# Two-layer modulated transformer: gated FFN with convolution, pooling and attention mixing

A Trainium2 kernel in Tile, and a series of changes to it. Each change is traced through the code, then its result is given.

The kernel runs two layers, each an FFN, a mixing block (convolution, pooling, windowed attention with a context stream) and a second FFN, on 512 tokens plus 256 context tokens. The FFN, `w_in` and `w_out` weights arrive as units of 1024 columns through "stg" tiles and are split by ScalarE and VectorE into a high and a low half in "hl" tiles, and most products on TensorE are sums of three partial products in PSUM banks. `w_next` consumes the units in the order that `init_stream` lists, which is the order in which `_weights` packs them on the host, except that each layer's eight `w_out` units are passed twice. Under `manual_schedule`, `defer` places side work such as softmax steps, norms and pooling on an event clock that `adv` advances with the matmul columns, and `flush` runs an event early where its result is needed. Tiles of a tag share that tag's slots, and tracked reads and writes of the tiles order the engines.

## The inputs

The reference program's inputs, by name, type and shape:

~~~text
x: float32 [1, 512, 1024]
c: float32 [1, 1024]
ctx: float32 [1, 256, 1024]
c_ctx: float32 [1024]
w_mod: float32 [2, 1024, 9216]
b_mod: float32 [2, 9216]
norm_g: float32 [2, 3, 1024]
ffn_w_in: float32 [2, 2, 1024, 5632]
ffn_w_out: float32 [2, 2, 2816, 1024]
w_in: float32 [2, 1024, 2560]
conv_w: float32 [2, 3, 256]
pool_w: float32 [2, 4, 64, 64]
pool_scale: float32 [2, 256]
rpb: float32 [2, 8, 15, 31]
w_out: float32 [2, 1024, 1024]
final_g: float32 [1024]
~~~

## The kernel

This version passes the check below.

~~~python
import heapq
import numpy as np
import concourse.bass as bass
from concourse import mybir
F32 = mybir.dt.float32
F32R = mybir.dt.float32r
AF = mybir.ActivationFunctionType
OP = mybir.AluOpType
AX = mybir.AxisListType
PSUM = bass.MemoryType.PSUM
DRAM = bass.MemoryType.DRAM
P = 128
D = 1024
KT = 8
NX = 512
NCTX = 256
T = NX + NCTX
NF = 22
DEPTH = 2
EPS = 1e-6
CHUNKS = [[0, 1]] + [list(range(2 + 4 * i, 6 + 4 * i)) for i in range(5)]
UNIT = 1024
FFN_UNITS = 66
MIX_UNITS = 20
LAYER_UNITS = 2 * FFN_UNITS + MIX_UNITS + 8
MIX_TILES = [None, 8, 12, 4, 0, 9, 13, 2, 6, None, 10, 14, 5, 1, 11, 15, 3, 7]
X, C = (0, 512, 0), (512, 256, 1)
XA, XB = (0, 256, 0), (256, 256, 0)
C_C, C_B, C_G, C_FG, C_CW, C_PS, C_PW = 0, 16, 160, 208, 216, 228, 232
NPAR = 232 + 512
K_ID, K_MASK, K_INV, K_EDGE = 0, 128, 224, 226
NCONST = 226 + 32
def flat(ap):
    return ap.rearrange("p a c -> p (a c)")
class Builder:
    NSTG, NHL, NG, NWM = 3, 6, 6, 3
    def __init__(self, tc, nc, ins, out):
        self.tc, self.nc, self.ins, self.out = tc, nc, ins, out
        self.cnt = 0
        self.t = self.base = 0.0
        self.events = []
        self.busy = False
        self.ready = set()
        self.sqs = {}
        self.sq_rest = None
        self.mod_done = set()
    def nm(self, s):
        self.cnt += 1
        return f"{s}_{self.cnt}"
    def bank(self):
        return self.psum.tile([P, 512], F32, tag="b", name=self.nm("b"))
    def tmp(self):
        return self.work.tile([P, 512], F32, tag="tmp", name=self.nm("tmp"))
    def small(self, n):
        return self.pers.tile([P, n], F32, tag="small", bufs=16, name=self.nm("sm"))
    def mixt(self, shape, tag, bufs, dt=F32):
        return self.mix.tile(shape, dt, tag=tag, bufs=bufs, name=self.nm(tag))
    def defer(self, us, fn, tag=None):
        self.cnt += 1
        heapq.heappush(self.events, (max(self.t, self.base) + us, self.cnt, tag, fn))
    def take(self, e):
        self.busy, busy = True, self.busy
        self.base, base = e[0], self.base
        e[3]()
        self.base, self.busy = base, busy
    def adv(self, cols):
        self.t += cols / 2400.0
        while not self.busy and self.events and self.events[0][0] <= self.t:
            self.take(heapq.heappop(self.events))
    def flush(self, until, *tags):
        while not until():
            e = min(x for x in self.events if x[2] in tags)
            self.events.remove(e)
            heapq.heapify(self.events)
            self.take(e)
    def flush_tag(self, tag, *more):
        self.flush(lambda: all(e[2] != tag for e in self.events), tag, *more)
    def flush_all(self):
        while self.events:
            self.take(heapq.heappop(self.events))
    def init_stream(self):
        order = []
        for l in range(DEPTH):
            b = l * LAYER_UNITS
            order += range(b, b + FFN_UNITS + MIX_UNITS)
            wo = list(range(b + FFN_UNITS + MIX_UNITS, b + FFN_UNITS + MIX_UNITS + 8))
            order += wo + wo
            order += range(b + FFN_UNITS + MIX_UNITS + 8, b + LAYER_UNITS)
        self.order = order
        self.w_dma = self.w_split = self.w_used = self.w_base = 0
        self.stg, self.hl, self.w_low = {}, {}, {}
    def w_load(self, upto):
        while self.w_dma < min(upto, len(self.order)):
            t = self.pers.tile([P, UNIT], F32, tag="stg", bufs=self.NSTG, name=self.nm("stg"))
            self.nc.sync.dma_start(t, self.ins["w"][self.order[self.w_dma]])
            self.stg[self.w_dma] = t
            self.w_dma += 1
    def w_prep(self, upto):
        while self.w_split < min(upto, len(self.order)):
            u = self.w_split
            self.w_load(u + 1)
            t = self.pers.tile([P, 2, 8, P], F32R, tag="hl", bufs=self.NHL, name=self.nm("hl"))
            self.nc.scalar.copy(flat(t[:, 0]), self.stg[u])
            self.hl[u] = self.w_low[u] = t
            self.w_split += 1
            self.defer(1.2, lambda u=u: self.w_rest(u), "low")
    def w_rest(self, u):
        if u in self.w_low:
            t = self.w_low.pop(u)
            self.nc.vector.tensor_tensor(flat(t[:, 1]), self.stg.pop(u), flat(t[:, 0]).bitcast(F32), OP.subtract)
            self.defer(1.0, lambda: self.w_load(u + 1 + self.NSTG), "load")
    def w_next(self, more=False):
        if not more:
            self.w_base = self.w_used
        u = self.w_used
        self.w_prep(max(self.w_base + self.NHL - 1, u + 1))
        for i in sorted(self.w_low):
            if i <= u:
                self.w_rest(i)
        self.w_used += 1
        return self.hl.pop(u)
    def w_free(self):
        self.w_base += 1
        self.w_prep(self.w_base + self.NHL - 1)
    def mm(self, w, b, xs, first, last):
        mm = self.nc.tensor.matmul
        whi, wlo = w[:, 0, b, :], w[:, 1, b, :]
        for o, hi, lo in xs:
            mm(o, whi, hi, start=first, stop=False)
            mm(o, whi, lo, start=False, stop=False)
        for o, hi, lo in xs:
            mm(o, wlo, hi, start=False, stop=last)
        self.adv(3 * sum(x[1].shape[-1] for x in xs))
    def mm3(self, o, a, b, first=True, last=True):
        mm = self.nc.tensor.matmul
        mm(o, a[0], b[0], start=first, stop=False)
        mm(o, a[0], b[1], start=False, stop=False)
        mm(o, a[1], b[0], start=False, stop=last)
        n = 1
        for d in b[0].shape[1:]:
            n *= d
        self.adv(3 * n)
    def transposes(self, ps, srcs):
        for i, a in enumerate(srcs):
            self.nc.tensor.transpose(ps[:, i * P:(i + 1) * P], a, self.ident)
        self.adv(260 * len(srcs))
    def split(self, hi, lo, src, wait=1.0, tag="split", after=None):
        self.nc.scalar.copy(hi, src)
        def low():
            self.nc.vector.tensor_tensor(lo, src, hi.bitcast(F32), OP.subtract)
            if after is not None:
                after()
        self.defer(wait, low, tag)
    def mod_put(self, l, c0, n, v, src):
        nc = self.nc
        dst = self.M[l][:, v, c0:c0 + n]
        b = C_B + l * 72 + c0
        slot = c0 // 8
        nc.vector.tensor_tensor(dst, src, self.par[:, b:b + n], OP.add)
        if slot % 3 == 1:
            g = C_G + (l * 3 + slot // 3) * 8 + c0 % 8
            nc.vector.scalar_tensor_tensor(out=dst, in0=dst, scalar=1.0, in1=self.par[:, g:g + n], op0=OP.add, op1=OP.mult)
        elif slot in (2, 8):
            nc.vector.tensor_scalar(dst, dst, 0.5, None, OP.mult)
        self.mod_done.add((l, c0))
    def mod_add(self, acc, k, src):
        for v in range(2):
            sc = self.sc[:, 2 * k + v: 2 * k + v + 1]
            if k == 0:
                self.nc.vector.tensor_scalar(acc[:, v], src, sc, None, OP.mult)
            else:
                self.nc.vector.scalar_tensor_tensor(out=acc[:, v], in0=src, scalar=sc, in1=acc[:, v], op0=OP.mult, op1=OP.add)
    def mod_fold(self, l, c0, n, acc):
        for v in range(2):
            ps = self.bank()
            self.transposes(ps, [acc[:, v, b * P:(b + 1) * P] for b in range(n)])
            r = self.small(4)[:, :n]
            self.nc.vector.tensor_reduce(r, ps[:, :n * P].rearrange("p (b c) -> p b c", b=n), axis=AX.X, op=OP.add)
            self.mod_put(l, c0, n, v, r)
    def mod_acc(self, n):
        return self.wm_pool.tile([P, 2, n * P], F32, tag="acc", bufs=1, name=self.nm("acc"))
    def mod_load(self, l, cb, kh):
        t = self.wm_pool.tile([P, 4, 512], F32, tag="wm", bufs=self.NWM, name=self.nm("wm"))
        self.nc.sync.dma_start(t, self.ins["wm"][l, cb, kh])
        return t
    def mod_chain(self, blocks, step=1.5, wait=8.0):
        if not blocks:
            return
        nxt = {}
        def block(i, w):
            l, cb = blocks[i]
            acc = self.mod_acc(4)
            more = i + 1 < len(blocks)
            def add(k):
                self.mod_add(acc, k, w[k // 4][:, k % 4, :])
                if k == 4 and more:
                    nxt[0] = self.mod_load(*blocks[i + 1], 0)
            def fold():
                self.mod_fold(l, cb * 4, 4, acc)
                if more:
                    nxt[1] = self.mod_load(*blocks[i + 1], 1)
                    w2 = dict(nxt)
                    self.defer(1.0, lambda: block(i + 1, w2), "mod")
            for k in range(KT):
                self.defer(k * step, lambda k=k: add(k), "mod")
            self.defer(KT * step + 3.0, fold, "mod")
        w = {kh: self.mod_load(*blocks[0], kh) for kh in range(2)}
        self.defer(wait, lambda: block(0, w), "mod")
    def mcol(self, l, v, slot, k):
        self.flush(lambda: any((l, slot * 8 + k - j) in self.mod_done for j in range(k % 4 + 1)), "mod")
        return self.M[l][:, v, slot * 8 + k: slot * 8 + k + 1]
    def sq_add(self, st, k):
        nc = self.nc
        c0, n, _ = st
        xs = self.x[k][:, c0:c0 + n]
        if k == 0:
            a = self.sqs[st] = self.work.tile([P, 512], F32, tag="sqs", bufs=2, name=self.nm("sqs"))
            nc.scalar.activation(a[:, :n], xs, AF.Square)
            return
        a = self.sqs[st]
        sq = self.tmp()
        nc.scalar.activation(sq[:, :n], xs, AF.Square)
        self.sq_flush()
        self.sq_rest = lambda: nc.vector.tensor_tensor(a[:, :n], a[:, :n], sq[:, :n], OP.add)
    def sq_flush(self):
        if self.sq_rest is not None:
            self.sq_rest()
            self.sq_rest = None
    def rstd(self, st):
        nc = self.nc
        nb = st[1] // P
        self.sq_flush()
        a = self.sqs.pop(st)
        ps = self.bank()
        self.transposes(ps, [a[:, b * P:(b + 1) * P] for b in range(nb)])
        ms, r, t = (self.small(4)[:, :nb] for _ in range(3))
        nc.vector.tensor_reduce(ms, ps[:, :nb * P].rearrange("p (b c) -> p b c", b=nb), axis=AX.X, op=OP.add)
        nc.vector.tensor_scalar(ms, ms, 1.0 / D, EPS, OP.mult, OP.add)
        nc.scalar.activation(t, ms, AF.Sqrt)
        nc.vector.reciprocal(r, t)
        nc.vector.tensor_tensor(t, r, r, OP.mult)
        nc.vector.tensor_tensor(t, t, ms, OP.mult)
        nc.vector.tensor_scalar(t, t, -0.5, 1.5, OP.mult, OP.add)
        nc.vector.tensor_tensor(r, r, t, OP.mult)
        return r
    def spread(self, st, r):
        bc = self.bank()
        self.transposes(bc, [r[:, b:b + 1].broadcast_to([P, P]) for b in range(st[1] // P)])
        return bc
    def norm_tile(self, l, i, st, bc, k):
        nc = self.nc
        c0, n, v = st
        a, sh = self.mcol(l, v, 3 * i + 1, k), self.mcol(l, v, 3 * i, k)
        t, hf = self.tmp()[:, :n], self.tmp()[:, :n]
        hi, lo = self.hhi[k][:, c0:c0 + n], self.hlo[k][:, c0:c0 + n]
        nc.vector.tensor_tensor(t, self.x[k][:, c0:c0 + n], bc[:, :n], OP.mult)
        nc.scalar.activation(hi, t, AF.Identity, bias=sh, scale=a)
        nc.gpsimd.tensor_scalar(hf, t, a, sh, OP.mult, OP.add)
        def rest():
            nc.vector.tensor_tensor(lo, hf, hi.bitcast(F32), OP.subtract)
            self.ready.add((st, k))
        return rest
    def with_rstd(self, st, then, wait):
        tag = ("norm", st)
        def first():
            r = self.rstd(st)
            self.defer(2.3, lambda: then(self.spread(st, r)), tag)
        self.defer(wait, first, tag)
    def norm(self, l, i, st, wait):
        self.ready -= {(st, k) for k in range(KT)}
        tag = ("norm", st)
        def tiles(bc, k, rest):
            more = self.norm_tile(l, i, st, bc, k) if k < KT else None
            if rest is not None:
                rest()
            if k < KT:
                self.defer(1.3 * st[1] / 512 if k else 0.0, lambda: tiles(bc, k + 1, more), tag)
        self.with_rstd(st, lambda bc: tiles(bc, 0, None), wait)
    def h(self, st, k):
        self.flush(lambda: (st, k) in self.ready, ("norm", st))
        c = slice(st[0], st[0] + st[1])
        return self.hhi[k][:, c], self.hlo[k][:, c]
    def gemm_group(self, st, tiles, ks, wof, src):
        ps = {t: self.bank()[:, :st[1]] for t in tiles}
        for ki, k in enumerate(ks):
            hi, lo = src(k)
            for t in tiles:
                w, b = wof(t, k)
                self.mm(w, b, [(ps[t], hi, lo)], ki == 0, ki == len(ks) - 1)
        return ps
    def gemm_last(self, l, slot, streams, ks, wget, src, then, skip=0, free=0):
        for si, st in enumerate(streams):
            for gr in ((0, 1, 2, 3), (4,), (5,), (6,), (7,)) if si == 0 else ((n,) for n in range(8)):
                if si == 0 and gr[0] < skip:
                    continue
                ps = self.gemm_group(st, gr, ks, wget(gr), lambda k: src(st, k))
                for n in gr:
                    self.x_update(l, slot, st, n, ps[n])
                    self.sq_add(st, n)
                if free and si == len(streams) - 1 and gr[-1] % free == free - 1:
                    self.w_free()
            then(st, self.W1 if si == 0 else self.W2)
    def x_update(self, l, slot, st, n, ps):
        c0, w, v = st
        xs = self.x[n][:, c0:c0 + w]
        self.nc.vector.scalar_tensor_tensor(out=xs, in0=ps, scalar=self.mcol(l, v, slot, n), in1=xs, op0=OP.mult, op1=OP.add)
    def gate(self, f, a_ps, b_ps, c0, n):
        nc = self.nc
        s = self.tmp()[:, :n]
        g = self.g[f]
        hi, lo = g[:, 0, c0:c0 + n], g[:, 1, c0:c0 + n]
        nc.scalar.activation(s, a_ps, AF.Silu)
        def prod():
            nc.vector.tensor_tensor(s, s, b_ps, OP.mult)
            self.defer(0.7, high, "gate")
        def high():
            nc.scalar.copy(hi, s)
            self.defer(0.7, low, "gate")
        def low():
            nc.vector.tensor_tensor(lo, s, hi.bitcast(F32), OP.subtract)
            self.g_cols[f] += n
        self.defer(0.6, prod, "gate")
    def joined(self, streams):
        return (X, C if C in streams else None)
    def ffn_in(self, f, streams):
        wa, wb = self.w_next(), self.w_next(True)
        _, part = self.joined(streams)
        bx = [self.bank() for _ in range(2)]
        bc = self.bank() if part else None
        for w, wt in enumerate((wa, wb)):
            for k in range(KT):
                xs = [(bx[w], self.hhi[k][:, :512], self.hlo[k][:, :512])]
                if part:
                    xs.append((bc[:, w * 256:(w + 1) * 256], self.hhi[k][:, 512:], self.hlo[k][:, 512:]))
                self.mm(wt, k, xs, k == 0, k == KT - 1)
        self.gate(f, bx[0], bx[1], 0, 512)
        if part:
            self.gate(f, bc[:, :256], bc[:, 256:], 512, 256)
    def ffn_in_first(self, fs, streams):
        ws = {}
        for f in fs:
            for w in (0, 1):
                ws[(f, w)] = self.w_next(len(ws) > 0)
        for st in streams:
            ps = self.gemm_group(st, list(ws), range(KT), lambda t, k: (ws[t], k), lambda k: self.h(st, k))
            for f in fs:
                self.gate(f, ps[(f, 0)], ps[(f, 1)], st[0], st[1])
    def ffn_out(self, l, slot, fs, streams, then=None):
        npu = 8 // len(fs)
        ws = []
        total = sum(s[1] for s in streams)
        def wof(n, f):
            if n // npu == len(ws):
                ws.append(self.w_next(then is not None and len(ws) > 0))
            return ws[n // npu], (n % npu) * len(fs) + fs.index(f)
        def src(st, f):
            self.flush(lambda: self.g_cols[f] == total, "gate")
            c = slice(st[0], st[0] + st[1])
            return self.g[f][:, 0, c], self.g[f][:, 1, c]
        if then is not None:
            self.gemm_last(l, slot, streams, fs, lambda gr: wof, src, then, free=npu)
            return
        full, part = self.joined(streams)
        for n in range(8):
            bx = self.bank()
            if part and n % 2 == 0:
                bc = self.bank()
            for fi, f in enumerate(fs):
                w, b = wof(n, f)
                xs = [(bx, *src(full, f))]
                if part:
                    xs.append((bc[:, n % 2 * 256:n % 2 * 256 + 256], *src(part, f)))
                self.mm(w, b, xs, fi == 0, fi == len(fs) - 1)
            self.x_update(l, slot, full, n, bx)
            if part and n % 2 == 1:
                for m in (n - 1, n):
                    self.x_update(l, slot, part, m, bc[:, m % 2 * 256:m % 2 * 256 + 256])
    def ffn(self, l, s, streams, mods, then, start=None):
        slot = 2 if s == 0 else 8
        self.g, self.g_cols = {}, dict.fromkeys(range(NF), 0)
        name = f"{l}{s}"
        with self.tc.tile_pool(name="wm" + name, bufs=1, reuse_waits="tile") as self.wm_pool, \
                self.tc.tile_pool(name="g" + name, bufs=1, reuse_waits="tile") as self.gpool:
            if start is not None:
                start()
            else:
                self.mod_chain(mods)
            pending = None
            for ci, fs in enumerate(CHUNKS):
                for f in fs:
                    self.g[f] = self.gpool.tile([P, 2, T], F32R, tag="g", bufs=self.NG, name=self.nm("g"))
                if ci == 0:
                    self.ffn_in_first(fs, streams)
                else:
                    for i, f in enumerate(fs):
                        self.ffn_in(f, streams)
                        if i == (1 if start is not None and ci == 1 else 0):
                            self.ffn_out(l, slot, pending, streams)
                pending = fs
            self.flush_tag("mod")
            self.ffn_out(l, slot, pending, streams, then)
    def project(self, w, streams, step=None):
        pieces = [(st, self.bank()[:, :st[1]]) for st in streams]
        for k in range(KT):
            self.mm(w, k, [(ps, *self.h(st, k)) for st, ps in pieces], k == 0, k == KT - 1)
            if step is not None:
                step(k)
        return pieces
    def values(self, half, w, tiles):
        nc = self.nc
        st = X if tiles[0] < 4 else C
        bs = [self.bank()[:, :256] for _ in tiles]
        for k in range(KT):
            self.h(st, k)
            wt = w[k // 4]
            ws = [flat(wt[:, i])[:, k % 4 * 256:k % 4 * 256 + 256] for i in range(2)]
            for t, o in zip(tiles, bs):
                c = slice(t * P, t * P + P)
                self.mm3(o, (self.hhi[k][:, c], self.hlo[k][:, c]), ws, k == 0, k == KT - 1)
        for b in range(0, len(tiles), 2):
            sb = self.tmp()
            for i in range(2):
                nc.scalar.copy(sb[:, i * 256:(i + 1) * 256], bs[b + i])
            rows = self.vd[tiles[b] * P:(tiles[b] + 2) * P, half * 256:(half + 1) * 256]
            nc.scalar.dma_start(rows.rearrange("(t p) n -> p t n", p=P), sb.rearrange("p (t n) -> p t n", t=2))
    def values_load(self, g):
        nc = self.nc
        vf = self.mixt([P, 10, P], "vf", 1)
        cols = slice(g * P, (g + 1) * P)
        rc = self.vd[0:512, cols].rearrange("(r c) n -> r c n", c=64)
        def load():
            for j in range(4):
                c = (0, 8, 24, 32)[j]
                for rg in range(2):
                    nc.scalar.dma_start(vf[:, 2 * j + rg, :], rc[4 * rg:4 * rg + 4, c:c + 32, :])
            nc.scalar.dma_start(vf[:, 8:10, :], self.vd[512:768, cols].rearrange("(t p) n -> p t n", p=P))
        self.defer(4.0 if g % 2 == 0 else 0.0, load, "attend")
        return vf
    def tables(self, l, g):
        es = []
        src = self.rpbd[l]
        for h in range(2):
            e = self.mixt([P, 512], "E", 2)
            ap = bass.AP(tensor=src.tensor, offset=src.offset + (2 * g + h) * 24 * 1024 + 7 * 64 + 15,
                         ap=[[1024 - 64, 8], [1024 - 1, 16], [1, 496]])
            self.nc.sync.dma_start(e[:, :496], ap)
            es.append(e.rearrange("p (r c) -> p r c", r=8))
        return es
    def qk(self, which, w, streams, dst):
        sc = 0.125 if which == "q" else 1.0
        for st, ps in self.project(w, streams):
            c = slice(st[0], st[0] + st[1])
            hi, lo = dst[0][:, c], dst[1][:, c]
            if which == "q":
                q = self.tmp()[:, :st[1]]
                if st is X:
                    self.nc.scalar.activation(q.rearrange("p (j r c) -> p r j c", j=4, r=8), ps.rearrange("p (r j c) -> p r j c", r=8, j=4),
                                              AF.Copy, scale=sc)
                else:
                    self.nc.scalar.activation(q, ps, AF.Copy, scale=sc)
                ps = q
            self.split(hi, lo, ps, tag="qk")
    def attend(self, l, g, kinds, step, vf, E):
        nc = self.nc
        q, k = self.q, self.k
        items = [(kind, h) for kind in kinds for h in range(2)]
        st, pts = {}, {}
        vhl = []
        def load_v():
            vhl.append(self.mixt([P, 2, 10, P], "vhl", 1, F32R))
            self.split(vhl[0][:, 0], vhl[0][:, 1], vf, 1.5, "attend")
        def scores(i):
            kind, h = items[i]
            r = slice(64 * h, 64 * h + 64)
            s = self.bank()
            if kind < 4:
                b0 = (0, 8, 24, 32)[kind]
                parts = [(lambda t: t[r, P * kind:P * kind + P],
                          lambda t: t[r, 0:512].rearrange("p (r c) -> p r c", c=64)[:, :, b0:b0 + 32]),
                         (lambda t: t[r, P * kind:P * kind + P], lambda t: t[r, 512:768])]
            else:
                parts = [(lambda t, u=u: t[r, 512 + u * P:512 + (u + 1) * P], lambda t: t[r, 512:768]) for u in range(2)]
            for j, (qf, kf) in enumerate(parts):
                self.mm3(s[:, j * 256:(j + 1) * 256], [qf(t) for t in q], [kf(t) for t in k])
            st[i] = s
        def soft(i):
            kind, h = items[i]
            s = st[i]
            p = self.mixt([P, 512], "p", self.NPB)
            m, nm, sm = self.small(2), self.small(2), self.small(2)
            if kind < 4:
                bt = self.mixt([P, 8, 32], "bt", 2)
                o, mk = (16, 8, 8, 0)[kind], (0, 1, 1, 2)[kind]
                mask = self.con[:, K_MASK + 32 * mk:K_MASK + 32 * mk + 32].unsqueeze(1).broadcast_to([P, 8, 32])
                nc.gpsimd.tensor_tensor(bt, E[h][:, :, o:o + 32], mask, OP.add)
                sl = self.mixt([P, 256], "sl", 2)
                nc.vector.tensor_reduce(m[:, 1:2], s[:, 256:512], axis=AX.X, op=OP.max)
                nc.vector.tensor_tensor_reduce(out=sl, in0=s[:, 0:256], in1=flat(bt), scale=1.0,
                                               scalar=m[:, 1:2], op0=OP.add, op1=OP.max, accum_out=m[:, 0:1])
                nc.vector.tensor_scalar(nm[:, 0:1], m[:, 0:1], -1.0, None, OP.mult)
                nc.scalar.activation(p[:, 0:256], sl, AF.Exp, bias=nm[:, 0:1], accum_out=sm[:, 0:1])
                nc.scalar.activation(p[:, 256:512], s[:, 256:512], AF.Exp, bias=nm[:, 0:1], accum_out=sm[:, 1:2])
            else:
                nc.vector.tensor_reduce(nm, s.rearrange("p (u c) -> p u c", u=2), axis=AX.X, op=OP.max, negate=True)
                for u in range(2):
                    c = slice(u * 256, (u + 1) * 256)
                    nc.scalar.activation(p[:, c], s[:, c], AF.Exp, bias=nm[:, u:u + 1], accum_out=sm[:, u:u + 1])
            st[i] = (p, sm)
        def scale(i):
            kind, h = items[i]
            p, sm = st[i]
            m = self.small(2)
            if kind < 4:
                nc.vector.tensor_tensor(m[:, 1:2], sm[:, 0:1], sm[:, 1:2], OP.add)
                nc.vector.reciprocal(m[:, 0:1], m[:, 1:2])
                nc.vector.tensor_scalar(p, p, m[:, 0:1], None, OP.mult)
            else:
                nc.vector.reciprocal(m, sm)
                for u in range(2):
                    c = slice(u * 256, (u + 1) * 256)
                    nc.vector.tensor_scalar(p[:, c], p[:, c], m[:, u:u + 1], None, OP.mult)
            st[i] = p
        def flip(i):
            kind, h = items[i]
            p = st.pop(i)
            ps = self.bank()
            self.transposes(ps, [p[:, c * P:(c + 1) * P] for c in range(4)])
            if h == 0:
                pts[i // 2] = self.mixt([P, 2, 4, 2, P], "pt", 2, F32R)
            pt = pts[i // 2]
            if kind < 4:
                src = ps.rearrange("p (c n) -> p c n", c=4)
                hi, lo = pt[:, 0, :, h, :], pt[:, 1, :, h, :]
            else:
                src = ps.rearrange("p (u c n) -> p c u n", u=2, c=2)
                v = pt.rearrange("p s (c hh) u n -> p s c hh u n", c=2)
                hi, lo = v[:, 0, :, h], v[:, 1, :, h]
            self.defer(0.5, lambda: self.split(hi, lo, src, 0.8, "attend"), "attend")
        def apply(j):
            kind = items[2 * j][0]
            pt = pts.pop(j)
            o = self.bank()
            v = vhl[0]
            y = self.y_tile(4 + g)
            if kind < 4:
                for c in range(4):
                    t = 2 * kind + c if c < 2 else 6 + c
                    self.mm3(o[:, :256], (v[:, 0, t], v[:, 1, t]), [flat(pt[:, i, c]) for i in range(2)], c == 0, c == 3)
                for h in range(2):
                    r = slice(64 * h, 64 * h + 64)
                    nc.scalar.copy(y[r, 0:512].rearrange("p (r c) -> p r c", c=64)[:, :, 16 * kind:16 * kind + 16],
                                   o[r, h * P:(h + 1) * P].rearrange("p (r c) -> p r c", c=16))
            else:
                pv = pt.rearrange("p s (c hh) u n -> p s c (hh u n)", c=2)
                for c in range(2):
                    self.mm3(o, (v[:, 0, 8 + c], v[:, 1, 8 + c]), [pv[:, i, c] for i in range(2)], c == 0, c == 1)
                for h in range(2):
                    r = slice(64 * h, 64 * h + 64)
                    nc.scalar.copy(y[r, 512:768], o[r, h * 256:(h + 1) * 256])
        def begin(i):
            scores(i)
            self.defer(0.7, lambda: soft(i), "attend")
            self.defer(self.L1, lambda: scale(i), "attend")
            self.defer(self.L2, lambda: fold(i), "attend")
        def fold(i):
            flip(i)
            if i % 2 == 1:
                self.defer(self.L3, lambda: apply(i // 2), "attend")
        self.defer(self.LV if g % 2 == 0 else 0.0, load_v, "attend")
        for i in range(len(items)):
            self.defer(0.5 + i * step, lambda i=i: begin(i), "scores")
    def conv_in(self, streams):
        nc = self.nc
        z = self.mixt([P, 772], "z", 2)
        for c in (0, 513, 770):
            nc.vector.memset(z[:, c:c + 1], 0.0)
        for st, ps in self.project(self.w_next(), streams):
            p = 1 if st is X else 514
            nc.scalar.copy(z[:, p:p + st[1]], ps)
        for st, ps in self.project(self.w_next(), streams):
            p = 1 if st is X else 514
            nc.vector.tensor_tensor(z[:, p:p + st[1]], z[:, p:p + st[1]], ps, OP.mult)
        self.z = z
    def conv_out(self, l, j, streams):
        nc = self.nc
        z = self.z
        cw = [self.par[:, C_CW + (l * 2 + j) * 3 + i:C_CW + (l * 2 + j) * 3 + i + 1] for i in range(3)]
        n = 769 if len(streams) == 2 else 512
        u = self.mixt([P, 772], "z", 2)
        nc.vector.tensor_scalar(u[:, 1:1 + n], z[:, 1:1 + n], cw[1], None, OP.mult)
        for i in (0, 2):
            nc.vector.scalar_tensor_tensor(out=u[:, 1:1 + n], in0=z[:, i:i + n], scalar=cw[i], in1=u[:, 1:1 + n], op0=OP.mult, op1=OP.add)
        for st, ps in self.project(self.w_next(), streams):
            p = 1 if st is X else 514
            nc.vector.tensor_tensor(self.y_tile(j)[:, st[0]:st[0] + st[1]], u[:, p:p + st[1]], ps, OP.mult)
    def pool(self, l, j, streams, step=None):
        nc = self.nc
        inv = self.con[:, K_INV + j:K_INV + j + 1]
        edge = self.con[:, K_EDGE + 16 * j:K_EDGE + 16 * j + 16]
        pw = self.par[:, C_PW + (l * 2 + j) * P:C_PW + (l * 2 + j + 1) * P]
        psc = self.par[:, C_PS + l * 2 + j:C_PS + l * 2 + j + 1]
        def begin(st, ps):
            c0, n, _ = st
            W = n + 24
            a, b = (self.mixt([P, 544], "pl", 2) for _ in range(2))
            v = self.tmp()[:, :n]
            nc.vector.memset(a[:, 0:12], 0.0)
            nc.vector.memset(a[:, 12 + n:W], 0.0)
            nc.scalar.copy(a[:, 12:12 + n], ps)
            nc.scalar.copy(v, ps)
            tt, tc = nc.vector.tensor_tensor, nc.vector.tensor_copy
            lower, upper = slice(0, 64), slice(64, 128)
            steps = [lambda: tt(b[:, 1:W], a[:, 0:W - 1], a[:, 1:W], OP.add)]
            d = 1
            if j == 1:
                steps += [lambda: tt(a[:, 2:W - 1], b[:, 1:W - 2], b[:, 3:W], OP.add),
                          lambda: tt(b[:, 4:W - 3], a[:, 2:W - 5], a[:, 6:W - 1], OP.add)]
                d = 4
            def ends():
                tt(a[:, 12:20], a[:, 12:20], edge[:, 0:8], OP.mult)
                tt(a[:, 4 + n:12 + n], a[:, 4 + n:12 + n], edge[:, 8:16], OP.mult)
            def less():
                nc.vector.scalar_tensor_tensor(out=v, in0=a[:, 12:12 + n], scalar=inv, in1=v, op0=OP.mult, op1=OP.subtract)
            def last():
                o = self.bank()
                nc.tensor.matmul(o[:, :n], pw, v, start=True, stop=True)
                self.adv(4 * n)
                nc.scalar.activation(self.y_tile(2 + j)[:, c0:c0 + n], o[:, :n], AF.Copy, scale=psc)
            steps += [lambda: tc(a[lower, 12:12 + n], b[lower, 12:12 + n]),
                      lambda: tt(a[upper, 12:12 + n], b[upper, 12 - d:12 - d + n], b[upper, 12 + d:12 + d + n], OP.add),
                      ends, less]
            for i, f in enumerate(steps):
                self.defer(1.2 + i * 1.2, f, "pool")
            self.defer(2.5 + len(steps) * 1.2, last, "pool")
        for i, (st, ps) in enumerate(self.project(self.w_next(), streams, step)):
            self.defer(0.3 + 12.0 * i, lambda st=st, ps=ps: begin(st, ps), "pool")
    def mixing(self, l, want):
        nc = self.nc
        both = len(want) == 2
        step = self.STEP[0 if both else 1]
        kinds = [0, 1, 2, 3, 4] if both else [0, 1, 2, 3]
        cols = T if both else NX
        self.vd = self.dram.tile([T, 512], F32, tag="vd", name=self.nm("vd"))
        qt = lambda n: [self.mixt([P, T], f"{n}{i}", 1, F32R) for i in range(2)]
        vf = {}
        for g in range(4):
            if g == 0:
                wv = [self.w_next(), self.w_next(True)]
                self.values(0, wv, (0, 1, 2, 3))
                E = self.tables(l, 0)
                self.q, self.k = qt("q"), qt("k")
                wq, wk = self.w_next(True), self.w_next(True)
                self.qk("q", wq, [X], self.q)
                self.qk("k", wk, [X], self.k)
                self.values(0, wv, (4, 5))
                vf[0] = self.values_load(0)
                if both:
                    self.qk("q", wq, [C], self.q)
                self.qk("k", wk, [C], self.k)
                self.y = {}
                for i, k in enumerate((4, 0, 5, 6, 2, 7, 1, 3)):
                    self.defer(i * 3.0, lambda k=k: self.park(k, cols), "park")
                self.flush_tag("qk")
            else:
                if g == 2:
                    wv = [self.w_next(), self.w_next(True)]
                    self.values(1, wv, (0, 1, 2, 3))
                    self.values(1, wv, (4, 5))
                w = self.w_next()
                pieces = []
                self.flush_tag("scores", "attend")
                E = self.tables(l, g)
                vf[g] = self.values_load(g)
                q, k = qt("q"), qt("k")
                self.qk("q", w, want, q)
                self.qk("k", self.w_next(), [X, C], k)
                self.flush_tag("qk")
                self.flush_tag("attend")
                self.q, self.k = q, k
            self.attend(l, g, kinds, step, vf[g], E)
            if g % 2 == 0:
                self.conv_in(want)
            else:
                self.conv_out(l, g // 2, want)
                self.pool(l, g // 2, want, self.y_step(cols) if g == 3 else None)
    def park(self, k, cols):
        self.nc.sync.dma_start(self.xd[k, :, :cols], self.x[k][:, :cols])
        self.y[k] = self.xy.tile([P, T], F32, tag="xy", name=self.nm("y"))
    def y_tile(self, k):
        self.flush(lambda: k in self.y, "park")
        return self.y[k]
    def y_split(self, k):
        nc = self.nc
        cols = self.y_cols
        self.split(self.hhi[k][:, :cols], self.hlo[k][:, :cols], self.y[k][:, :cols], 1.0, ("y", k))
        x = self.xy.tile([P, T], F32, tag="xy", name=self.nm("x"))
        self.xs[k] = x
        self.defer(3.0, lambda: nc.sync.dma_start(x[:, :cols], self.xd[k, :, :cols]), "x")
    def y_step(self, cols):
        self.y_cols, self.xs = cols, {}
        def step(k):
            if k in (0, 1, 4, 5, 6):
                self.defer(1.0, lambda: self.y_split(k), ("y", k))
        return step
    def mix_out(self, l, streams, then):
        ws = {}
        def wget(gr):
            for n in gr:
                ws[n] = self.w_next(n > gr[0])
            return lambda n, k: (ws[n], k)
        def y(st, k):
            if k not in self.xs and k in (2, 3, 7):
                if k == 7:
                    self.flush_tag("scores", "attend")
                self.flush_tag("attend" if k == 7 else "pool")
                self.y_split(k)
            self.flush_tag(("y", k))
            c = slice(st[0], st[0] + st[1])
            return self.hhi[k][:, c], self.hlo[k][:, c]
        st = streams[0]
        ps = self.gemm_group(st, (0, 1, 2, 3), [0, 1, 4, 5, 6, 2, 3, 7], wget((0, 1, 2, 3)), lambda k: y(st, k))
        self.flush_tag("x")
        self.x = [self.xs[k] for k in range(KT)]
        for n in range(4):
            self.x_update(l, 5, st, n, ps[n])
            self.sq_add(st, n)
        self.gemm_last(l, 5, streams, range(KT), wget, y, then, skip=4)
    def start(self):
        nc = self.nc
        w = {}
        def load(*idx):
            for i in idx:
                w[i] = self.wm_pool.tile([P, 8, 256], F32, tag="wm", bufs=self.NWM, name=self.nm("wm"))
                nc.sync.dma_start(w[i], self.ins["wm0"][i])
        def tensor(c0, w):
            ps = self.bank()
            for k in range(KT):
                nc.tensor.matmul(ps[:2, :256], self.sc[:, 2 * k: 2 * k + 2], w[:, k, :], start=(k == 0), stop=(k == KT - 1))
            row = self.tmp()
            nc.scalar.copy(row[:2, :256], ps[:2, :256])
            pc = self.bank()
            for b in range(2):
                nc.tensor.transpose(pc[:, 2 * b: 2 * b + 2], row[:2, b * P:(b + 1) * P], self.ident[:2, :2])
            for v in range(2):
                self.mod_put(0, c0, 2, v, pc[:, v:4:2])
        load(0, 1)
        for k in range(KT):
            nc.sync.dma_start(self.x[k][:, :512], self.ins["x"][k, :, :512])
        self.w_load(self.NSTG)
        load(2)
        tensor(0, w[0])
        tensor(8, w[1])
        load(3)
        for k in range(KT):
            nc.sync.dma_start(self.x[k][:, 512:], self.ins["x"][k, :, 512:])
        for k in range(KT):
            self.sq_add(X, k)
        bc = {X: self.spread(X, self.rstd(X))}
        rest = [self.norm_tile(0, 0, X, bc[X], k) for k in range(2)]
        for f in rest:
            f()
        load(4)
        def pre(st, k):
            if st is X and k % 2 == 1 and k < 7:
                g = (k + 1) // 2
                acc = self.mod_acc(2)
                for kk in range(KT):
                    self.mod_add(acc, kk, w[2 * g][:, kk, :])
                tensor(8 + 2 * g, w[2 * g + 1])
                load(*((5, 6), (7,), ())[g - 1])
                self.mod_fold(0, 2 * g, 2, acc)
                rest = [self.norm_tile(0, 0, X, bc[X], kk) for kk in (k + 1, k + 2)]
                for f in rest:
                    f()
                if k == 5:
                    self.mod_chain([(0, cb) for cb in range(4, 18)], 1.3, 0.0)
                if k == 3:
                    for kk in range(KT):
                        self.sq_add(C, kk)
                    bc[C] = self.spread(C, self.rstd(C))
            elif st is C:
                self.norm_tile(0, 0, C, bc[C], k)()
        for st in (X, C):
            for k in range(KT):
                self.defer(0.0, lambda st=st, k=k: pre(st, k), ("norm", st))
    def build(self):
        tc, nc = self.tc, self.nc
        self.NPB, self.L1, self.L2, self.L3, self.LV = 3, 3.5, 6.0, 4.0, 12.0
        self.W1, self.W2 = 1.5, 8.0
        self.STEP = (4.0, 3.6)
        self.mod_step = 1.5
        with tc.tile_pool(name="psum", bufs=8, space=PSUM, reuse_waits="tile") as self.psum, \
                tc.tile_pool(name="dram", bufs=1, space=DRAM) as self.dram, \
                tc.tile_pool(name="pers", bufs=1) as self.pers, \
                tc.tile_pool(name="xy", bufs=8) as self.xy, \
                tc.tile_pool(name="work", bufs=5, reuse_waits="tile") as self.work, \
                tc.manual_schedule():
            pers = self.pers
            self.par = pers.tile([P, NPAR], F32, name="par")
            self.con = pers.tile([P, NCONST], F32, name="con")
            nc.sync.dma_start(self.par, self.ins["par"])
            nc.sync.dma_start(self.con, self.ins["con"])
            self.ident = self.con[:, K_ID:K_ID + P]
            self.sc = pers.tile([P, 16], F32, name="sc")
            nc.scalar.activation(self.sc, self.par[:, C_C:C_C + 16], AF.Silu)
            self.M = [pers.tile([P, 2, 72], F32, name=f"M{l}") for l in range(DEPTH)]
            self.hhi = [pers.tile([P, T], F32R, name=f"hhi{k}") for k in range(KT)]
            self.hlo = [pers.tile([P, T], F32R, name=f"hlo{k}") for k in range(KT)]
            self.rpbd = [self.dram.tile([8, 24, 1024], F32, name=f"rpbd{l}") for l in range(DEPTH)]
            self.xd = self.dram.tile([KT, P, T], F32, name="xd")
            self.x = [self.xy.tile([P, T], F32, tag="xy", name=self.nm("x")) for _ in range(KT)]
            self.init_stream()
            for l in range(DEPTH):
                first = [(0, cb) for cb in range(4, 18)] if l == 0 else [(1, cb) for cb in range(8, 18)]
                self.ffn(l, 0, [X, C], first, lambda *a: self.norm(l, 1, *a), self.start if l == 0 else None)
                if l == 0:
                    for ll in range(DEPTH):
                        nc.sync.dma_start(self.rpbd[ll], self.ins["rpb"][ll].unsqueeze(1).broadcast_to([8, 24, 1024]))
                post = [X, C] if l == 0 else [XA, XB]
                with tc.tile_pool(name=f"mix{l}", bufs=1, reuse_waits="tile") as self.mix:
                    self.mixing(l, [X, C] if l == 0 else [X])
                    self.mix_out(l, post, lambda *a: self.norm(l, 2, *a))
                second = [(1, cb) for cb in range(8)] if l == 0 else []
                self.ffn(l, 1, post, second, (lambda *a: self.norm(1, 0, *a)) if l == 0 else self.finish)
            self.flush_all()
    def finish(self, st, wait):
        nc = self.nc
        c0, n, _ = st
        def last(bc):
            for k in range(KT):
                o = self.tmp()[:, :n]
                fg = self.par[:, C_FG + k:C_FG + k + 1]
                nc.vector.scalar_tensor_tensor(out=o, in0=self.x[k][:, c0:c0 + n], scalar=fg, in1=bc[:, :n], op0=OP.mult, op1=OP.mult)
                nc.sync.dma_start(self.out[k, :, c0:c0 + n], o)
        self.with_rstd(st, last, wait)
def _weights(ffn_w_in, ffn_w_out, w_in, w_out):
    units = []
    def ffn(l, s):
        a = ffn_w_in[l, s].reshape(KT, P, 2, NF, P).transpose(3, 2, 1, 0, 4).reshape(NF, 2, P, UNIT)
        b = ffn_w_out[l, s].reshape(NF, P, 8, P)
        pend = None
        def outs(fs):
            c = b[fs].transpose(1, 2, 0, 3).reshape(P, -1, UNIT)
            units.extend(c[:, i] for i in range(c.shape[1]))
        for ci, fs in enumerate(CHUNKS):
            for i, f in enumerate(fs):
                units.extend(a[f])
                if i == (1 if l == s == 0 and ci == 1 else 0) and pend is not None:
                    outs(pend)
            pend = fs
        outs(pend)
    for l in range(DEPTH):
        ffn(l, 0)
        w = w_in[l].reshape(KT, P, 20, P)
        v = 0
        for t in MIX_TILES:
            if t is None:
                vs = w[:, :, 16 + 2 * v:18 + 2 * v].reshape(2, 4, P, 2 * P).transpose(0, 2, 1, 3).reshape(2, P, UNIT)
                units.extend(vs)
                v += 1
            else:
                units.append(w[:, :, t].transpose(1, 0, 2).reshape(P, UNIT))
        w = w_out[l].reshape(KT, P, 8, P)
        for n in range(8):
            units.append(w[:, :, n].transpose(1, 0, 2).reshape(P, UNIT))
        ffn(l, 1)
    return np.stack(units)
def _columns(a):
    return np.ascontiguousarray(a.reshape(-1, P).T)
def _params(c, c_ctx, b_mod, norm_g, final_g, conv_w, pool_scale, pool_w):
    par = np.zeros((P, NPAR), np.float32)
    par[:, 0:16:2] = _columns(c[0])
    par[:, 1:16:2] = _columns(c_ctx)
    par[:, C_B:C_B + 144] = _columns(b_mod)
    par[:, C_G:C_G + 48] = _columns(norm_g)
    par[:, C_FG:C_FG + 8] = _columns(final_g)
    par[:, C_CW:C_CW + 12] = _columns(conv_w.reshape(DEPTH, 3, 2, P).transpose(0, 2, 1, 3))
    par[:, C_PS:C_PS + 4] = _columns(pool_scale)
    pw = par[:, C_PW:C_PW + 512].reshape(P, 4, P)
    for l in range(DEPTH):
        for g in range(4):
            r = slice(64 * (g % 2), 64 * (g % 2) + 64)
            pw[r, l * 2 + g // 2, r] = pool_w[l, g]
    par[:, C_PW:C_PW + 512] = pw.reshape(P, 512)
    return par
def _constants():
    con = np.zeros((P, NCONST), np.float32)
    con[:, K_ID:K_ID + P] = np.eye(P, dtype=np.float32)
    qc = np.arange(P)[:, None] % 16
    i = np.arange(32)[None, :]
    for m, lo in enumerate((np.maximum(qc - 8, 0), qc, np.minimum(qc + 8, 16))):
        con[:, K_MASK + 32 * m:K_MASK + 32 * m + 32] = np.where((i >= lo) & (i < lo + 16), 0.0, -1e30)
    for j in range(2):
        for half in range(2):
            w = (2, 4, 8, 16)[2 * j + half]
            r = slice(64 * half, 64 * half + 64)
            con[r, K_INV + j] = 1.0 / w
            left, right = w // 2, w - 1 - w // 2
            for e in range(8):
                con[r, K_EDGE + 16 * j + e] = w / (right + min(left, e) + 1)
                con[r, K_EDGE + 16 * j + 8 + e] = w / (left + min(right, 7 - e) + 1)
    return con
def kernel(x, c, ctx, c_ctx, w_mod, b_mod, norm_g, ffn_w_in, ffn_w_out, w_in, conv_w, pool_w, pool_scale, rpb, w_out, final_g):
    import concourse.bacc as bacc
    import concourse.tile as tile
    from concourse.bass_utils import run_bass_kernel_spmd
    x, c, ctx, c_ctx, w_mod, b_mod, norm_g, ffn_w_in, ffn_w_out, w_in, conv_w, pool_w, pool_scale, rpb, w_out, final_g = (
        np.asarray(a) for a in (x, c, ctx, c_ctx, w_mod, b_mod, norm_g, ffn_w_in, ffn_w_out, w_in, conv_w, pool_w, pool_scale,
                                rpb, w_out, final_g))
    rp = np.zeros((DEPTH, 8, 16, 64), np.float32)
    rp[:, :, :15, 16:47] = rpb
    host = {
        "x": np.concatenate([x[0], ctx[0]]).T.reshape(KT, P, T),
        "w": _weights(ffn_w_in, ffn_w_out, w_in, w_out),
        "wm": w_mod.reshape(DEPTH, 2, 4, P, 18, 512).transpose(0, 4, 1, 3, 2, 5),
        "wm0": w_mod[0, :, :2048].reshape(KT, P, 2, 4, 256).transpose(3, 2, 1, 0, 4).reshape(8, P, KT, 256),
        "par": _params(c, c_ctx, b_mod, norm_g, final_g, conv_w, pool_scale, pool_w),
        "con": _constants(),
        "rpb": rp.reshape(DEPTH, 8, 1024),
    }
    nc = bacc.Bacc("TRN2", target_bir_lowering=False, num_devices=1, dynamic_dma_scratch_size=1024)
    arrays, ins = {}, {}
    for n, a in host.items():
        a = np.ascontiguousarray(a)
        arrays[f"in_{n}_dram"] = a
        ins[n] = nc.dram_tensor(f"in_{n}_dram", a.shape, mybir.dt.from_np(a.dtype), kind="ExternalInput").ap()
    out = nc.dram_tensor("out_0_dram", (KT, P, NX), F32, kind="ExternalOutput").ap()
    with tile.TileContext(nc) as tc:
        Builder(tc, nc, ins, out).build()
    r = run_bass_kernel_spmd(nc, [arrays], core_ids=[0])
    return np.ascontiguousarray(r.results[0]["out_0_dram"].reshape(D, NX).T).reshape(1, NX, D)
~~~

## The check

Each version is built for the chip and then run in the instruction-level simulator with its race detector on. The run must end, and the outputs must be finite and agree with the reference within bounds. A version can fail by a data race (a PSUM bank conflict among them), a semaphore race, a deadlock, NaN or inf, wrong values, a read of memory that it has not written, or a refusal by the build. The simulator fills memory that was never written with NaN and refuses most reads of bytes that still belong to an earlier tile. Tile gives a tile its slot at its first write; tiles of one tag take their slots in the order in which the code first writes them, while other ready work may be reordered; a deadlock over slots is found when the kernel is built.

## Change 1, to the kernel above

~~~diff
--- before.py
+++ after.py
@@ -599,7 +599,8 @@
         edge = self.con[:, K_EDGE + 16 * j:K_EDGE + 16 * j + 16]
         pw = self.par[:, C_PW + (l * 2 + j) * P:C_PW + (l * 2 + j + 1) * P]
         psc = self.par[:, C_PS + l * 2 + j:C_PS + l * 2 + j + 1]
-        def begin(st, ps):
+        wait = 0.0
+        for st, ps in self.project(self.w_next(), streams, step):
             c0, n, _ = st
             W = n + 24
             a, b = (self.mixt([P, 544], "pl", 2) for _ in range(2))
@@ -610,30 +611,29 @@
             nc.scalar.copy(v, ps)
             tt, tc = nc.vector.tensor_tensor, nc.vector.tensor_copy
             lower, upper = slice(0, 64), slice(64, 128)
-            steps = [lambda: tt(b[:, 1:W], a[:, 0:W - 1], a[:, 1:W], OP.add)]
+            steps = [lambda a=a, b=b, W=W: tt(b[:, 1:W], a[:, 0:W - 1], a[:, 1:W], OP.add)]
             d = 1
             if j == 1:
-                steps += [lambda: tt(a[:, 2:W - 1], b[:, 1:W - 2], b[:, 3:W], OP.add),
-                          lambda: tt(b[:, 4:W - 3], a[:, 2:W - 5], a[:, 6:W - 1], OP.add)]
+                steps += [lambda a=a, b=b, W=W: tt(a[:, 2:W - 1], b[:, 1:W - 2], b[:, 3:W], OP.add),
+                          lambda a=a, b=b, W=W: tt(b[:, 4:W - 3], a[:, 2:W - 5], a[:, 6:W - 1], OP.add)]
                 d = 4
-            def ends():
+            def ends(a=a, n=n):
                 tt(a[:, 12:20], a[:, 12:20], edge[:, 0:8], OP.mult)
                 tt(a[:, 4 + n:12 + n], a[:, 4 + n:12 + n], edge[:, 8:16], OP.mult)
-            def less():
+            def less(a=a, n=n, v=v):
                 nc.vector.scalar_tensor_tensor(out=v, in0=a[:, 12:12 + n], scalar=inv, in1=v, op0=OP.mult, op1=OP.subtract)
-            def last():
+            def last(c0=c0, n=n, v=v):
                 o = self.bank()
                 nc.tensor.matmul(o[:, :n], pw, v, start=True, stop=True)
                 self.adv(4 * n)
                 nc.scalar.activation(self.y_tile(2 + j)[:, c0:c0 + n], o[:, :n], AF.Copy, scale=psc)
-            steps += [lambda: tc(a[lower, 12:12 + n], b[lower, 12:12 + n]),
-                      lambda: tt(a[upper, 12:12 + n], b[upper, 12 - d:12 - d + n], b[upper, 12 + d:12 + d + n], OP.add),
+            steps += [lambda a=a, b=b, n=n: tc(a[lower, 12:12 + n], b[lower, 12:12 + n]),
+                      lambda a=a, b=b, n=n, d=d: tt(a[upper, 12:12 + n], b[upper, 12 - d:12 - d + n], b[upper, 12 + d:12 + d + n], OP.add),
                       ends, less]
             for i, f in enumerate(steps):
-                self.defer(1.2 + i * 1.2, f, "pool")
-            self.defer(2.5 + len(steps) * 1.2, last, "pool")
-        for i, (st, ps) in enumerate(self.project(self.w_next(), streams, step)):
-            self.defer(0.3 + 12.0 * i, lambda st=st, ps=ps: begin(st, ps), "pool")
+                self.defer(1.0 + wait + i * 1.2, f, "pool")
+            wait += len(steps) * 1.2
+            self.defer(2.5 + wait, last, "pool")
     def mixing(self, l, want):
         nc = self.nc
         both = len(want) == 2
@@ -845,7 +845,7 @@
         for ci, fs in enumerate(CHUNKS):
             for i, f in enumerate(fs):
                 units.extend(a[f])
-                if i == (1 if l == s == 0 and ci == 1 else 0) and pend is not None:
+                if i == 0 and pend is not None:
                     outs(pend)
             pend = fs
         outs(pend)
~~~

The change writes `a` and `v` in `pool` as soon as `project` returns, for each stream in turn, binds the deferred steps' variables as defaults, changes their delays, and makes `_weights` place pending output units after each chunk's first input pair. Two things are to be checked: whether two "pl" slots suffice in the new first-write order, and whether `_weights` packs units in the order `ffn` consumes them.

In layer 0 `streams` is `[X, C]`. `project` returns both pieces as one list, and the loop body calls `adv` only inside the deferred `last`, so no event runs between the two streams. `nc.vector.memset(a[:, 0:12], 0.0)` first writes X's `a`, then C's `a`. Each `b` is first written by its own deferred first step, `tt(b[:, 1:W], a[:, 0:W - 1], a[:, 1:W], OP.add)`. Tag "pl" has 2 slots, and the two `a` tiles fill them.

X's first step wants a slot for X's `b`. X's `a` is read by that very step, so it stays held. C's `a` waits for C's first step, which first writes C's `b`, and that stands behind X's `b` in the tag's order. Neither slot can be released, and the circle is closed.

`_weights` holds a second fault: it packs chunk 0's outputs as units 6 and 7, while `ffn`, given `start`, takes 6 and 7 for `f` 3. That spoils values only in a run. Slots are settled at the build, so the deadlock comes first.

Verdict: it deadlocks.

Result: the version deadlocked.

~~~text
DeadlockException: Deadlock detected!
Tile stg_1461_6525 (needed by I-6526, InstDMACopy from kernel.py::95) is waiting for a slot of tag 'stg' of pool 'pers' (bufs=3); all of that tag's slots are held by stg_1316_6117, stg_1354_6229, stg_1393_6352.
Tile pl_1434_6479 (needed by I-6510, InstTensorTensor from kernel.py::614) is waiting for a slot of tag 'pl' of pool 'mix0' (bufs=2); all of that tag's slots are held by pl_1433_6478, pl_1442_6485.
If the tiles on a line above must be live at the same time, raise bufs= for their tag or give some of them another tag.
  line 928, in kernel: with tile.TileContext(nc) as tc:
~~~

## Change 2, to the kernel above

~~~diff
--- before.py
+++ after.py
@@ -493,7 +493,7 @@
                 o, mk = (16, 8, 8, 0)[kind], (0, 1, 1, 2)[kind]
                 mask = self.con[:, K_MASK + 32 * mk:K_MASK + 32 * mk + 32].unsqueeze(1).broadcast_to([P, 8, 32])
                 nc.gpsimd.tensor_tensor(bt, E[h][:, :, o:o + 32], mask, OP.add)
-                sl = self.mixt([P, 256], "sl", 2)
+                sl = p[:, 0:256]
                 nc.vector.tensor_reduce(m[:, 1:2], s[:, 256:512], axis=AX.X, op=OP.max)
                 nc.vector.tensor_tensor_reduce(out=sl, in0=s[:, 0:256], in1=flat(bt), scale=1.0,
                                                scalar=m[:, 1:2], op0=OP.add, op1=OP.max, accum_out=m[:, 0:1])
~~~

The change drops the separate "sl" tile in `soft` and lets the biased scores occupy `p[:, 0:256]`, over which the first `Exp` then writes its result. Two things are to be checked: whether that `Exp` reads every score before it overwrites it, and whether a "p" slot is free at the now earlier first write by `tensor_tensor_reduce`.

`tensor_tensor_reduce` writes 256 biased scores to `p[:, 0:256]` and their maximum, taken together with `m[:, 1:2]`, to `m[:, 0:1]`. The first `Exp` then uses the same 256 fp32 addresses, in the same order, as input and output. The Trainium skill's page "ScalarE: Activation LUTs" defines ACTIVATE per element as `func(scale * in + bias)`. Result i needs only score i and replaces only score i, which has been read by then. The second `Exp` reads `s` and writes `p[:, 256:512]`, and no other line reads `sl`.

`NPB` gives tag "p" 3 slots. The old and the new first write lie in the same call of `soft(i)`, so the tiles are still first written in item order. Item i+3 reuses the slot of item i, whose last readers are the transposes in `flip(i)`. From `begin(i)`, `fold(i)` is deferred by `L2`, 6.0. `soft(i+3)` falls three steps of at least 3.6 plus 0.7 later, at about 11.5 or more. The transposes are issued first and need nothing of item i+3, so the slot comes free for VectorE's write.

Verdict: it passes the check.

Result: the version passed the check.

## Change 3, to the kernel above

This one passes the check and is taken as given; later changes start from it.

~~~diff
--- before.py
+++ after.py
@@ -743,6 +743,14 @@
                 nc.tensor.transpose(pc[:, 2 * b: 2 * b + 2], row[:2, b * P:(b + 1) * P], self.ident[:2, :2])
             for v in range(2):
                 self.mod_put(0, c0, 2, v, pc[:, v:4:2])
+        def tiles(st, ks):
+            rest = None
+            for k in ks:
+                more = self.norm_tile(0, 0, st, bc[st], k)
+                if rest is not None:
+                    rest()
+                rest = more
+            rest()
         load(0, 1)
         for k in range(KT):
             nc.sync.dma_start(self.x[k][:, :512], self.ins["x"][k, :, :512])
~~~

## Change 4, on top of change 3

~~~diff
--- before.py
+++ after.py
@@ -33,7 +33,7 @@
 def flat(ap):
     return ap.rearrange("p a c -> p (a c)")
 class Builder:
-    NSTG, NHL, NG, NWM = 3, 6, 6, 3
+    NSTG, NHL, NG, NWM = 4, 6, 6, 3
     def __init__(self, tc, nc, ins, out):
         self.tc, self.nc, self.ins, self.out = tc, nc, ins, out
         self.cnt = 0
@@ -88,6 +88,7 @@
             order += range(b + FFN_UNITS + MIX_UNITS + 8, b + LAYER_UNITS)
         self.order = order
         self.w_dma = self.w_split = self.w_used = self.w_base = 0
+        self.w_limit = 4
         self.stg, self.hl, self.w_low = {}, {}, {}
     def w_load(self, upto):
         while self.w_dma < min(upto, len(self.order)):
@@ -96,7 +97,7 @@
             self.stg[self.w_dma] = t
             self.w_dma += 1
     def w_prep(self, upto):
-        while self.w_split < min(upto, len(self.order)):
+        while self.w_split < min(upto, self.w_limit, len(self.order)):
             u = self.w_split
             self.w_load(u + 1)
             t = self.pers.tile([P, 2, 8, P], F32R, tag="hl", bufs=self.NHL, name=self.nm("hl"))
@@ -183,7 +184,7 @@
         t = self.wm_pool.tile([P, 4, 512], F32, tag="wm", bufs=self.NWM, name=self.nm("wm"))
         self.nc.sync.dma_start(t, self.ins["wm"][l, cb, kh])
         return t
-    def mod_chain(self, blocks, step=1.5, wait=8.0):
+    def mod_chain(self, blocks, first=0, wait=8.0):
         if not blocks:
             return
         nxt = {}
@@ -191,6 +192,7 @@
             l, cb = blocks[i]
             acc = self.mod_acc(4)
             more = i + 1 < len(blocks)
+            step = 1.5 if i < first else 2.6
             def add(k):
                 self.mod_add(acc, k, w[k // 4][:, k % 4, :])
                 if k == 4 and more:
@@ -394,7 +396,7 @@
                 else:
                     for i, f in enumerate(fs):
                         self.ffn_in(f, streams)
-                        if i == (1 if start is not None and ci == 1 else 0):
+                        if i == 0:
                             self.ffn_out(l, slot, pending, streams)
                 pending = fs
             self.flush_tag("mod")
@@ -422,7 +424,7 @@
             for i in range(2):
                 nc.scalar.copy(sb[:, i * 256:(i + 1) * 256], bs[b + i])
             rows = self.vd[tiles[b] * P:(tiles[b] + 2) * P, half * 256:(half + 1) * 256]
-            nc.scalar.dma_start(rows.rearrange("(t p) n -> p t n", p=P), sb.rearrange("p (t n) -> p t n", t=2))
+            nc.sync.dma_start(rows.rearrange("(t p) n -> p t n", p=P), sb.rearrange("p (t n) -> p t n", t=2))
     def values_load(self, g):
         nc = self.nc
         vf = self.mixt([P, 10, P], "vf", 1)
@@ -493,7 +495,7 @@
                 o, mk = (16, 8, 8, 0)[kind], (0, 1, 1, 2)[kind]
                 mask = self.con[:, K_MASK + 32 * mk:K_MASK + 32 * mk + 32].unsqueeze(1).broadcast_to([P, 8, 32])
                 nc.gpsimd.tensor_tensor(bt, E[h][:, :, o:o + 32], mask, OP.add)
-                sl = self.mixt([P, 256], "sl", 2)
+                sl = p[:, 0:256]
                 nc.vector.tensor_reduce(m[:, 1:2], s[:, 256:512], axis=AX.X, op=OP.max)
                 nc.vector.tensor_tensor_reduce(out=sl, in0=s[:, 0:256], in1=flat(bt), scale=1.0,
                                                scalar=m[:, 1:2], op0=OP.add, op1=OP.max, accum_out=m[:, 0:1])
@@ -732,10 +734,12 @@
             for i in idx:
                 w[i] = self.wm_pool.tile([P, 8, 256], F32, tag="wm", bufs=self.NWM, name=self.nm("wm"))
                 nc.sync.dma_start(w[i], self.ins["wm0"][i])
-        def tensor(c0, w):
+        def products(i):
             ps = self.bank()
             for k in range(KT):
-                nc.tensor.matmul(ps[:2, :256], self.sc[:, 2 * k: 2 * k + 2], w[:, k, :], start=(k == 0), stop=(k == KT - 1))
+                nc.tensor.matmul(ps[:2, :256], self.sc[:, 2 * k: 2 * k + 2], w[i][:, k, :], start=(k == 0), stop=(k == KT - 1))
+            return ps
+        def columns(c0, ps):
             row = self.tmp()
             nc.scalar.copy(row[:2, :256], ps[:2, :256])
             pc = self.bank()
@@ -756,41 +760,38 @@
             nc.sync.dma_start(self.x[k][:, :512], self.ins["x"][k, :, :512])
         self.w_load(self.NSTG)
         load(2)
-        tensor(0, w[0])
-        tensor(8, w[1])
-        load(3)
+        ps = [products(0), products(1)]
+        for k in range(KT):
+            self.sq_add(X, k)
+        columns(0, ps[0])
+        columns(8, ps[1])
+        r = self.rstd(X)
+        self.w_prep(4)
+        bc = {X: self.spread(X, r)}
+        load(3, 4)
         for k in range(KT):
             nc.sync.dma_start(self.x[k][:, 512:], self.ins["x"][k, :, 512:])
-        for k in range(KT):
-            self.sq_add(X, k)
-        bc = {X: self.spread(X, self.rstd(X))}
-        rest = [self.norm_tile(0, 0, X, bc[X], k) for k in range(2)]
-        for f in rest:
-            f()
-        load(4)
-        def pre(st, k):
-            if st is X and k % 2 == 1 and k < 7:
-                g = (k + 1) // 2
-                acc = self.mod_acc(2)
-                for kk in range(KT):
-                    self.mod_add(acc, kk, w[2 * g][:, kk, :])
-                tensor(8 + 2 * g, w[2 * g + 1])
-                load(*((5, 6), (7,), ())[g - 1])
-                self.mod_fold(0, 2 * g, 2, acc)
-                rest = [self.norm_tile(0, 0, X, bc[X], kk) for kk in (k + 1, k + 2)]
-                for f in rest:
-                    f()
-                if k == 5:
-                    self.mod_chain([(0, cb) for cb in range(4, 18)], 1.3, 0.0)
-                if k == 3:
-                    for kk in range(KT):
-                        self.sq_add(C, kk)
-                    bc[C] = self.spread(C, self.rstd(C))
-            elif st is C:
-                self.norm_tile(0, 0, C, bc[C], k)()
-        for st in (X, C):
+        tiles(X, (0, 1))
+        def group(g):
+            acc = self.mod_acc(2)
+            for kk in range(KT):
+                self.mod_add(acc, kk, w[2 * g][:, kk, :])
+            ps = products(2 * g + 1)
+            load(*((5, 6), (7,), ())[g - 1])
+            columns(8 + 2 * g, ps)
+            self.mod_fold(0, 2 * g, 2, acc)
+            tiles(X, (2 * g, 2 * g + 1))
+        def context():
+            self.w_limit = len(self.order)
+            self.w_prep(6)
             for k in range(KT):
-                self.defer(0.0, lambda st=st, k=k: pre(st, k), ("norm", st))
+                self.sq_add(C, k)
+            bc[C] = self.spread(C, self.rstd(C))
+            tiles(C, range(KT))
+        for g in range(1, 4):
+            self.defer(1.3 * g, lambda g=g: group(g), ("norm", X))
+        self.defer(10.0, context, ("norm", C))
+        self.defer(20.0, lambda: self.mod_chain([(0, cb) for cb in range(4, 18)], 2), "mod")
     def build(self):
         tc, nc = self.tc, self.nc
         self.NPB, self.L1, self.L2, self.L3, self.LV = 3, 3.5, 6.0, 4.0, 12.0
~~~

The change reorders `start` into `group` and `context` events, caps `w_prep` with `w_limit`, adds a staging buffer, retimes `mod_chain`, puts scores in `p`, moves the `vd` store to `nc.sync`, and always calls `ffn_out` after a chunk's first `ffn_in`. Two things are to be checked: whether `context` lifts `w_limit` before `w_next` needs a fifth unit, and whether `ffn` consumes units in the order `_weights` packs.

`w_prep` now stops at `w_limit`, which is 4. `ffn_in_first` takes units 0 to 3 for `f` 0 and 1, multiplies stream X, then stream C. For C, `h` flushes tag `("norm", C)` until `(C, 0)` is in `ready`. The event of that tag is `context`, whose first line is `self.w_limit = len(self.order)`. Unit 4 is asked for by `ffn_in` of `f` 2, after `ffn_in_first` has returned, so the limit is lifted before it is needed.

`_weights` is untouched: for `l == s == 0` and `ci == 1` it appends the pending outputs at `i` 1. The packed order is 4, 5 for `f` 2, then 6, 7 for `f` 3, then 8, 9 for the outputs of chunk 0. `ffn` now calls `ffn_out` at `i` 0. With `npu` 4 it takes two units, 6 and 7, and `ffn_in` of `f` 3 takes 8 and 9. The counts agree again from unit 10, so nothing stalls. But `x_update` adds products with input weights, and `gate` of `f` 3 is formed from output weights. The later norms and updates read that `x`, so the output values are wrong.

Verdict: it gives wrong values.

Result: the version gave wrong values.

~~~text
output 0 (1, 512, 1024): relative error 1.049e+00 (under 2e-2 is asked for); farthest at (0, 175, 95): 47.97842788696289 for -52.634307861328125
~~~
